# A change to a kernel

A Trainium2 kernel in raw Bass. Each change is traced through the code before it is run; then its result is given, and at the end why.

## The inputs

From the reference program:

~~~python
D_MODEL = 1024
BATCH = 1
SEQ = 1024
DEPTH = 1
DEC_BATCH = 1
DEC_SEQ = 64
PAST_LEN = 1024
CHUNK = 64
QUERY_BLOCK = 128
MIX_WIDTH = D_MODEL
RET_HEADS = 4
RET_HEAD_DIM = MIX_WIDTH // 2 // RET_HEADS
RET_WIDTH = RET_HEADS * RET_HEAD_DIM
RET_ROPE_THETA = 10000.0
ATT_HEADS = 8
ATT_HEAD_DIM = (MIX_WIDTH - RET_WIDTH) // ATT_HEADS
ATT_WIDTH = ATT_HEADS * ATT_HEAD_DIM
ATT_KV_HEADS = 2
ATT_ROT_DIM = ATT_HEAD_DIM // 4
ATT_ROPE_THETA = 500000.0
IDX_HEADS = 8
IDX_DIM = 64
IDX_ROT_DIM = IDX_DIM // 4
MAX_TOPK = 256
NORM_EPS = 1e-6
SPLIT_SIZES = (RET_WIDTH, RET_WIDTH, RET_WIDTH, RET_WIDTH,
               ATT_WIDTH, ATT_KV_HEADS * ATT_HEAD_DIM, ATT_KV_HEADS * ATT_HEAD_DIM, ATT_WIDTH,
               IDX_HEADS * IDX_DIM, IDX_DIM, IDX_HEADS)
D_IN = sum(SPLIT_SIZES)
SPLIT_POINTS = tuple(sum(SPLIT_SIZES[:i + 1]) for i in range(len(SPLIT_SIZES) - 1))
kernel_name = "hybrid_retention_dsa_stream_step"
_drawn_inputs = setup_inputs
def setup_inputs(seed: int = 0) -> dict:
    key = jax.random.key(seed)
    ks = jax.random.split(key, 11)
    f32 = jnp.float32
    return {
        'x_prompt': jax.random.normal(ks[0], (BATCH, SEQ, D_MODEL), f32),
        'x_sample': jax.random.normal(ks[1], (DEC_BATCH, DEC_SEQ, D_MODEL), f32),
        'state_ret': 0.05 * jax.random.normal(ks[2], (DEPTH, DEC_BATCH, RET_HEADS, RET_HEAD_DIM, RET_HEAD_DIM), f32),
        'cache_k': jax.random.normal(ks[3], (DEPTH, DEC_BATCH, PAST_LEN, ATT_KV_HEADS, ATT_HEAD_DIM), f32),
        'cache_v': jax.random.normal(ks[4], (DEPTH, DEC_BATCH, PAST_LEN, ATT_KV_HEADS, ATT_HEAD_DIM), f32),
        'cache_kidx': jax.random.normal(ks[5], (DEPTH, DEC_BATCH, PAST_LEN, IDX_DIM), f32),
        'norm_g': 1.0 + 0.05 * jax.random.normal(ks[6], (DEPTH, D_MODEL), f32),
        'w_in': jax.random.normal(ks[7], (DEPTH, D_MODEL, D_IN), f32) * (D_MODEL ** -0.5),
        'ret_gn_g': 1.0 + 0.05 * jax.random.normal(ks[8], (DEPTH, RET_WIDTH), f32),
        'w_out': jax.random.normal(ks[9], (DEPTH, MIX_WIDTH, D_MODEL), f32) * (MIX_WIDTH ** -0.5),
        'final_g': 1.0 + 0.05 * jax.random.normal(ks[10], (D_MODEL,), f32),
    }
def setup_inputs(seed=0):
    import zlib
    import numpy as np
    out = dict(_drawn_inputs(seed))
    spreads = {}
    factors = {'ret_gn_g': 3.006, 'cache_k': 2.672}
    for name, (base, spread) in spreads.items():
        noise = np.random.default_rng([zlib.crc32(name.encode()), seed]).standard_normal(out[name].shape)
        drawn = base * np.exp(spread * noise) if base else spread * noise
        out[name] = __import__('jax').numpy.asarray(drawn.astype(out[name].dtype))
    for name, factor in factors.items():
        out[name] = (out[name] * factor).astype(out[name].dtype)
    return out
~~~

## The kernel

This version passes the check below. Parts that the changes do not touch are left out, as marked.

~~~python
from contextlib import ExitStack
from math import erf, sqrt
import numpy as np
import concourse.bass as bass
from concourse import mybir
F32 = mybir.dt.float32
F32R = mybir.dt.float32r
BF16 = mybir.dt.bfloat16
ALU = mybir.AluOpType
ACT = mybir.ActivationFunctionType
AX_X = mybir.AxisListType.X
P = 128
D = 1024
KD = D // P
SEQ, DEC, PAST = 1024, 64, 1024
CHUNK = 64
NT = SEQ // P
TILES = NT + 1
SAMPLE = NT
RH, RD = 4, 128
AH, HD, KVH = 8, 64, 2
# ... lines 22 to 26 left out
BW = 512
# ... lines 28 to 45 left out
def groups_of(t):
# ... lines 47 to 53 stand in the diff
    order, last, exps = scores(0) + scores(1) + [("exp", 0, 0)], None, 1
# ... lines 55 to 79 left out
PRODUCTS = 3 * KD
def index_order(t):
    order, steps, done = [], [("index", h, c) for h in range(heads_of(t)) for c in range(len(chunks_of(t)))], 0
    spread = -(-len(steps) * 3 // 4)
    for i, step in enumerate(steps):
        order.append(step)
        if i < spread and t != SAMPLE:
# ... lines 87 to 93 stand in the diff
    if t == SAMPLE:
        order += [("fold", 0, c) for c in range(len(chunks_of(t)))]
# ... lines 96 to 103 stand in the diff
def normal_quantile(share):
# ... lines 105 to 125 left out
    first = (m < DEC) & (n < 2 * DEC)
# ... lines 127 to 151 left out
def hybrid_stream_step(nc, x_prompt, x_sample, state_ret, cache_k, cache_v, cache_kidx, norm_g, w_in,
# ... lines 153 to 155 left out
    xp, xs = x_prompt[0], x_sample[0]
# ... lines 157 to 165 left out
    ks_out, vs_out, is_out = (a[0, 0] for a in (k_s, v_s, kidx_s))
# ... lines 167 to 172 stand in the diff
            size = int(np.prod(shape[1:])) * (2 if dt == BF16 else 4)
            where = place if at is None else at
            t = nc.alloc_sbuf_tensor_at(name, shape, dt, offset=where[0])
            where[0] += (size + 31) // 32 * 32
            return t
        SLOTS = 4
# ... lines 179 to 182 left out
        at = [where_slots + (SLOTS - 1) * w_bytes]
        early = [sb(f"early{g}", [P, EARLY, BW], at=at) for g in range(2)]
        at = [where_slots + (2 * SLOTS - 1) * w_bytes]
        early += [sb(f"early{g}", [P, EARLY, BW], at=at) for g in range(2, 4)]
        STAGES = 3
# ... lines 188 to 200 left out
# ... lines 201 to 208 stand in the diff
        kiT_hi, kiT_lo = (sb(f"kiT_{x}", [P, NK], F32R) for x in ("hi", "lo"))
# ... lines 210 to 233 left out
        at = [phase_start]
# ... lines 235 to 240 left out
        state_s = sb("state_s", [P, RH, RD], at=at)
# ... lines 242 to 247 left out
        mT_hi, mT_lo = (sb(f"mT_{x}", [P, KD, P], F32R, at=at) for x in ("hi", "lo"))
# ... lines 249 to 254 left out
        def sem(name):
            return ctx.enter_context(nc.semaphore(name))
        const_in = sem("const_in")
        x_in = sem("x_in")
# ... lines 259 to 266 left out
# ... lines 267 to 272 stand in the diff
# ... lines 273 to 306 left out
        turn = [0]
        def take(key, b=None):
            if b is None:
                b = turn[0] % (NB - 1)
                turn[0] += 1
            use[key] = (b, uses[b])
            uses[b] += 1
# ... lines 314 to 317 left out
        def take_attention(t):
# ... lines 319 to 326 stand in the diff
                    take((*step, t))
            take(("attended", t), NB - 1)
        def take_rows(t):
            for s in ("iq", "kv"):
                take((s, "A", t))
# ... lines 332 to 338 stand in the diff
# ... lines 339 to 353 left out
            for name, banks in (("turn_ci", 2 * (t == NT - 1)), ("turn_ck", 4 * (t == SAMPLE))):
                for b in range(banks):
# ... lines 356 to 374 stand in the diff
        def of(key):
            return bank[bank_use(key)[0]]
        def wait_filled(eng, key):
            b, n = bank_use(key)
            eng.wait_ge(filled[b], n + 1)
        def wait_drained(eng, key):
            b, n = bank_use(key)
            eng.wait_ge(drained[b], n + 1)
# ... lines 383 to 386 left out
        def fills(key):
# ... lines 388 to 416 stand in the diff
# ... lines 417 to 437 left out
        def turned_heads(t, key, r=slice(0, P)):
# ... lines 439 to 441 left out
        def packed(t, dst, half, r=slice(0, P)):
# ... lines 443 to 447 left out
# ... lines 448 to 471 stand in the diff
                 + [(None, "ci", 0), (None, "ck", 0), (None, "ck", 1)]
                 + slot_items(0, "rk") + slot_items(2, "rv") + slot_items(1, "rg")
                 + slot_items(3, "ag") + slot_items(0, "wo0") + slot_items(2, "wo1"))
        COLS = {"iq": [(C_IQ, 0, BW)], "kv": [(C_IK, 0, HD), (C_AK, HD, 2 * KVH * HD), (C_IW, HD + 2 * KVH * HD, IH)],
                "aq": [(C_AQ, 0, BW)], "rq": [(C_RQ, 0, BW)], "rk": [(C_RK, 0, BW)], "rv": [(C_RV, 0, BW)],
                "rg": [(C_RG, 0, BW)], "ag": [(C_AG, 0, BW)], "wo0": [(0, 0, BW)], "wo1": [(BW, 0, BW)]}
        item_no = {(w, k): i for i, (_, w, k) in enumerate(items)}
# ... lines 479 to 490 left out
        for slot, w, k in items:
# ... lines 492 to 497 left out
        SLOT = {w: slot for slot, w, _ in items}
        WIDTH = {w: sum(c[2] for c in COLS[w]) for w in COLS}
# ... lines 500 to 507 left out
        def _(sp):
            def load(i):
                slot, w, k = items[i]
                buf, (done, _) = raw(i), staged[i]
                if i >= N_EARLY + STAGES:
                    slot2, w2, k2 = items[i - STAGES]
                    if slot2 is None:
                        sp.wait_ge(doubled, DOUBLED[w2, k2])
                    else:
                        sp.wait_ge(w_split, split_no[w2, k2])
                if w == "ci":
                    sp.dma_start(buf[:].rearrange("p (b d) -> p b d", d=HD), ic).then_inc(done, 16)
                elif w == "ck":
                    sp.dma_start(buf[:].rearrange("p (b n) -> p b n", n=P), kc[:, 4 * k:4 * k + 4, :])\
                      .then_inc(done, 16)
                else:
                    rows = wo_rows if w.startswith("wo") else w_rows
                    for src, dst, n in COLS[w]:
                        sp.dma_start(buf[:, dst:dst + n], rows[:, k, src:src + n]).then_inc(done, 16)
            def load_early(w):
                for k in range(0, KD, EARLY):
                    i = item_no[w, k]
                    if i >= 4 * EARLY:
                        _, w2, k2 = items[i - 3 * EARLY - 1]
                        sp.wait_ge(w_split, split_no[w2, k2])
# ... lines 533 to 555 stand in the diff
            sp.dma_start(fold_t[:], fold).then_inc(const_in, 16)
# ... lines 557 to 625 stand in the diff
                    mm = pe.transpose(of(key)[:, j * P:(j + 1) * P], rows[:, j * P:(j + 1) * P], ident[:])
                mm.then_inc(*fills(key))
            def turn_heads(key, row, heads):
# ... lines 629 to 631 left out
                mm.then_inc(*fills(key))
# ... lines 633 to 644 left out
            def index(t):
# ... lines 646 to 651 left out
                for kind, h, c in index_order(t):
                    if kind == "aq":
# ... lines 654 to 660 stand in the diff
# ... lines 661 to 676 left out
            def between(name, t):
# ... lines 678 to 681 left out
                elif name == "turn":
# ... lines 683 to 690 stand in the diff
                if t == SAMPLE:
                    for b in range(4):
                        wait_drained(pe, ("turn_ck", b))
                for kind, h, n in attention_order(t):
# ... lines 695 to 715 left out
                    else:
# ... lines 717 to 727 left out
                        if last:
                            if h == heads_of(t) - 1:
                                mm.then_inc(*fills(("attended", t)))
                            else:
                                mm.then_inc(value_done, 1)
# ... lines 733 to 739 stand in the diff
# ... lines 740 to 752 left out
            def retain(t, st, ahead, first=False):
# ... lines 754 to 781 left out
                wait_drained(pe, ("scores", "R", t))
                key = ("out", "R", t)
                wait_free(pe, key)
                for h in range(RH):
                    out = of(key)[:, h * RD:(h + 1) * RD]
                    pe.matmul(out, rqdT[:, h, :], st[:, h, :], start=True, stop=False)
                    mm = pe.matmul(out, rsT[:, h, :], rv_row[:, h, :], start=False, stop=True)
# ... lines 789 to 822 stand in the diff
                    if t_last and half == 0:
                        turn_mixed(SAMPLE)
# ... lines 825 to 832 stand in the diff
                i = item_no[w, k]
# ... lines 834 to 841 left out
            def hi(key, dst, src=None):
                wait_filled(act, key)
                act.copy(dst, of(key)[:] if src is None else src).then_inc(hi_ready, 1)
# ... lines 845 to 847 left out
            def square_x(t):
                act.wait_ge(x_in, 32 * (t + 1))
# ... lines 850 to 853 left out
            def hi_queries(name, t, dst):
# ... lines 855 to 866 stand in the diff
# ... lines 867 to 922 left out
            for w in ("iq", "kv"):
# ... lines 924 to 930 stand in the diff
# ... lines 931 to 935 left out
            for t in range(TILES):
# ... lines 937 to 965 left out
                else:
# ... lines 967 to 973 stand in the diff
                        hi(("turn_ci", half), kiT_hi[:, half * BW:(half + 1) * BW])
# ... lines 975 to 996 left out
            def square(t):
# ... lines 998 to 1001 left out
                for h in range(RH):
                    ins = act.activation(ro[:, h, :], of(key)[:, h * RD:(h + 1) * RD], ACT.Square,
# ... lines 1004 to 1029 stand in the diff
            for k in range(4):
                round_w("wo0", k)
            def gates(t):
                for half, name in enumerate(("rg", "ag")):
                    key = (name, "O", t)
                    wait_filled(act, key)
                    if not (isinstance(t, int) and t == 0):
                        act.wait_ge(mixed_ready, 2 * t - 1 + half)
                    act.activation(gate[:, half * BW:(half + 1) * BW], of(key)[:], ACT.Silu)\
                       .then_inc(*drains(key))
            def hi_mixed(t):
                for half in range(2):
# ... lines 1042 to 1061 stand in the diff
        def _(dve):
# ... lines 1063 to 1071 left out
            def mean_square(rows, no):
                for half in range(2):
                    ins = dve.bn_stats(stats[:, half, :], rows[:, half * BW:(half + 1) * BW])
                ins.then_inc(stat_done, 1)
                parts = stats[:].rearrange("p a (b c) -> p (a b) c", c=3)
                dve.wait_ge(stat_done, STAT * no + 1)
                dve.tensor_tensor(mean2[:], parts[:, :, 1], parts[:, :, 1], ALU.mult).then_inc(stat_done, 1)
                dve.wait_ge(stat_done, STAT * no + 2)
                dve.scalar_tensor_tensor(out=mean2[:], in0=parts[:, :, 2], scalar=4.0 / D, in1=mean2[:],
                                         op0=ALU.mult, op1=ALU.add).then_inc(stat_done, 1)
                dve.wait_ge(stat_done, STAT * no + 3)
                dve.tensor_reduce(mean_sq[:, 0:1], mean2[:], AX_X, ALU.add).then_inc(stat_done, 1)
# ... lines 1084 to 1094 stand in the diff
                dve.tensor_tensor(dst, of(key)[:] if src is None else src, hi.bitcast(F32), ALU.subtract)\
                   .then_inc(*drains(key))
            def lo_below(t, key, half):
                r = slice(HD, P)
                lo(key, hi_no(*key), packed(t, iqT, half, r), packed(t, iqT, half, r), turned_heads(t, key, r))
# ... lines 1100 to 1109 stand in the diff
                steps[0] += 1
                ins.then_inc(topk_step, 1)
                dve.wait_ge(topk_step, steps[0])
            def add_index(t):
# ... lines 1114 to 1120 stand in the diff
                    key = ("index", h, c, t)
# ... lines 1122 to 1171 left out
            def choose(t):
# ... lines 1173 to 1179 left out
                with dve.If(off > 0):
# ... lines 1181 to 1183 left out
                    with dve.Fori(0, TOPK // 8):
# ... lines 1185 to 1187 left out
                        dve.match_replace(work[:, 0:n], top8[:], work[:, 0:n], TAKEN).then_inc(whole_step, 1)
# ... lines 1189 to 1197 stand in the diff
                    s = slice(t * P, t * P + (DEC if t == SAMPLE else P))
                    n = s.stop - s.start
                    dve.wait_ge(hi_ready, hi_no("turn_kv", "A", t))
# ... lines 1201 to 1207 left out
            def attend(t):
# ... lines 1209 to 1243 left out
                dve.tensor_tensor(ao[:, 0:heads * HD].rearrange("p (h d) -> p h d", d=HD),
                                  of(key)[:, 0:heads * HD].rearrange("p (h d) -> p h d", d=HD),
# ... lines 1246 to 1259 stand in the diff
            for t in range(TILES):
# ... lines 1261 to 1319 left out
            def retain(t, st, length):
                key = ("kv", "R", t)
                wait_filled(dve, key)
                wait_filled(dve, ("out", "R", t))
                for h in range(RH):
                    ins = dve.scalar_tensor_tensor(out=st[:, h, :], in0=st[:, h, :],
                                                   scalar=float(np.exp(LOG_GAMMA[h] * length)),
                                                   in1=of(key)[:, h * RD:(h + 1) * RD], op0=ALU.mult, op1=ALU.add)
                ins.then_inc(*drains(key))
                key = ("out", "R", t)
                dve.wait_ge(squared, t + 1)
                dve.tensor_scalar(group_sq[:], group_sq[:], 1.0 / RD, EPS, ALU.mult, ALU.add).then_inc(ms_ready, 1)
                dve.wait_ge(rstd_ready, power_no("retained", t) + 1)
                for h in range(RH):
                    ins = dve.scalar_tensor_tensor(out=ro[:, h, :], in0=of(key)[:, h * RD:(h + 1) * RD],
                                                   scalar=rstd[:, h:h + 1], in1=gn_t[:, h * RD:(h + 1) * RD],
                                                   op0=ALU.mult, op1=ALU.mult)
                ins.then_inc(*drains(key))
# ... lines 1338 to 1383 stand in the diff
                    s = slice(half_ * BW, (half_ + 1) * BW)
# ... lines 1385 to 1391 left out
            def output(t):
# ... lines 1393 to 1401 left out
                dve.wait_ge(rstd_ready, power_no("y", t) + 1)
                dve.scalar_tensor_tensor(out=y_row[:], in0=y_row[:], scalar=rstd[:, 0:1], in1=fg_t[:],
# ... lines 1404 to 1423 stand in the diff
# ... lines 1424 to 1429 left out
        def _(pool):
            def power(no, width):
                pool.wait_ge(ms_ready, no + 1)
                src = mean_sq[:, 1:2] if width == 1 else group_sq[:]
                pool.tensor_tensor(rstd[:, 0:width], src, cst[:, 8:9].broadcast_to([P, width]), ALU.pow)\
                    .then_inc(rstd_ready, 1)
# ... lines 1436 to 1506 left out
            def double(what, half, row, free):
                i = item_no[what, half]
                pool.wait_ge(*staged[i])
                wait_filled(pool, free)
                pool.tensor_copy(row[:], raw(i)[:].rearrange("p (b d) -> p b d", d=HD).unsqueeze(2)
                                 .broadcast_to([P, AH, 2, HD])).then_inc(doubled, 1)
# ... lines 1513 to 1527 left out
            for t in range(TILES):
# ... lines 1529 to 1535 left out
                if t + 1 < TILES:
                    rotate_iq(t + 1)
# ... lines 1538 to 1544 stand in the diff
                if t == NT - 1:
# ... lines 1546 to 1552 stand in the diff
            store_attended(SAMPLE)
            pool.wait_ge(ao_stored, AO_STORES)
            for dst, src in ((dec_t, decay), (dec_s, decay_sample), (start_t, from_start)):
                pool.dma_start(dst[:].rearrange("p h n -> p (h n)"), src).then_inc(r_const_in, 16)
            pool.dma_start(gn_t[:], gn_row.broadcast_to([P, BW]))\
                .then_inc(r_const_in, 16)
            pool.dma_start(state_s[:], state_ret[0, 0].rearrange("h d e -> d h e")).then_inc(r_const_in, 16)
# ... lines 1560 to 1574 left out
            def store_ro(t):
                wait_drained(pool, ("out", "R", t))
                pool.dma_start(ret_mem[bass.ds(t * P, P), :], ro[:].rearrange("p h d -> p (h d)"))\
# ... lines 1578 to 1590 stand in the diff
            retain_tile(0)
# ... lines 1592 to 1598 stand in the diff
            wait_drained(pool, ("kv", "R", NT - 1))
            pool.dma_start(ret_p[0, 0].rearrange("h d e -> d h e"), state[:]).then_inc(state_stored, 16)
            decay_queries(SAMPLE)
            def load_mix(t):
# ... lines 1603 to 1614 stand in the diff
                    pool.dma_start(y_sample[0], y_row[0:DEC, :]).then_inc(y_stored, 16)
                else:
# ... lines 1617 to 1623 stand in the diff
            pool.dma_start(ret_s[0, 0].rearrange("h d e -> d h e"), state_s[:]).then_inc(state_stored, 16)
            finish(0)
# ... lines 1626 to 1633 stand in the diff
_INS = ["x_prompt", "x_sample", "state_ret", "cache_k", "cache_v", "cache_kidx", "norm_g", "w_in", "ret_gn_g",
# ... lines 1635 to 1652 left out
~~~

## The check

Each version is built for the chip and then run in the instruction-level simulator with its race detector on. The run must end, and the outputs must be finite and agree with the reference within bounds. A version can fail by a data race, a semaphore race, a deadlock, NaN or inf, wrong values, a read of memory that it has not written, or a refusal by the build. The simulator fills memory that was never written with NaN and refuses most reads of bytes that still belong to an earlier tile.

## Change 1, to the kernel above

~~~diff
--- before.py
+++ after.py
@@ -47,7 +47,7 @@
     blocks = [(b, min(P, keys_of(t) - b * P)) for b in range(-(-keys_of(t) // P))]
     return [blocks[i:i + 4] for i in range(0, len(blocks), 4)]
 BETWEEN_HEADS = {1: "kv", 5: "turn"}
-LATE = {(NT - 1, 1): ("aq", SAMPLE), (NT - 1, 2): ("x", TILES)}
+LATE = {(NT - 1, 1): ("aq", SAMPLE)}
 def attention_order(t):
     scores = lambda h: [("score", h, c) for c in range(len(chunks_of(t)))]
     groups = range(len(groups_of(t)))
@@ -87,7 +87,7 @@
             upto = PRODUCTS * (i + 1) // spread
             order.append(("aq", done, upto))
             done = upto
-        if i == spread // 2:
+        if i == spread // 2 and t != SAMPLE:
             order.append(("scale", t + 1, 0))
         if i == spread and t != SAMPLE:
             order.append(("x", t + 1, 0))
@@ -96,8 +96,6 @@
     return order
 def index_steps(t):
     return [step[1:] for step in index_order(t) if step[0] == "index"]
-def x_of(t):
-    return ("A", t) if t < TILES else ("R", 0)
 SMALL = 28 + 2 * TILES
 def searched(t):
     return keys_of(t) > TOPK
@@ -167,6 +165,7 @@
     ks_out, vs_out = (a.rearrange("t h d -> t (h d)") for a in (ks_out, vs_out))
     att_mem = nc.dram_tensor("attended", (TILES * P, BW), F32).ap()
     ret_mem = nc.dram_tensor("retained", (TILES * P, BW), F32).ap()
+    xT_mem = nc.dram_tensor("turned_x", (TILES * P, 2, D), F32).ap()
     with ExitStack() as ctx:
         place = [(nc.sbuf_base + 63) // 32 * 32]
         def sb(name, shape, dt=F32, at=None):
@@ -201,8 +200,9 @@
         x_rstd = sb("x_rstd", [P, 1])
         xin = sb("xin", [P, D])
         x_heads = xin[:].rearrange("p (h a d) -> p h a d", a=2, d=HD)
-        xT_hi = sb("xT_hi", [P, KD, P], F32R)
-        xT_lo = sb("xT_lo", [P, KD, P], F32R)
+        xT = sb("xT", [P, 2, KD, P], F32R)
+        xT_hi, xT_lo = xT[:, 0], xT[:, 1]
+        xT_raw = xT[:].bitcast(F32).rearrange("p a k n -> p a (k n)")
         phase_start = place[0]
         NK = PAST + DEC
         kT = sb("kT", [P, KVH, NK], F32R)
@@ -267,6 +267,9 @@
         ms_ready = sem("ms_ready")
         rstd_ready = sem("rstd_ready")
         xn_ready = sem("xn_ready")
+        xT_stored = sem("xT_stored")
+        xT_in = [sem(f"xT_in{half}") for half in range(2)]
+        xT_half_used = sem("xT_half_used")
         hi_ready = sem("hi_ready")
         rowed = sem("rowed")
         rope_step = sem("rope_step")
@@ -319,8 +322,6 @@
             for step in attention_order(t):
                 if step[:2] == ("between", "turn"):
                     take_turned(step[2])
-                elif step[:2] == ("between", "x"):
-                    take_x(step[2])
                 elif step[0] == "between" and step[1] != "weights":
                     take((step[1], "A", step[2]))
                 elif step[0] in ("score", "turn"):
@@ -332,7 +333,7 @@
             take_turned(t)
         def take_x(t):
             for half in range(2):
-                take((f"x{half}", *x_of(t)))
+                take((f"x{half}", "A", t))
         take_x(0)
         take_rows(0)
         for t in range(TILES):
@@ -356,19 +357,14 @@
                     take((name, b))
         take_attention(SAMPLE)
         base_r = list(uses)
-        for b in (3, 4):
-            base_r[b] -= 1
-        R_BANK = {"q": (0, 0), "k": (1, 0), "v": (2, 0), "x0": (3, 0), "x1": (4, 0), "turn_q": (5, 0),
-                  "turn_k": (6, 0), "kv": (6, 1), "scores": (7, 0), "out": (7, 1)}
-        R_USES = [1, 1, 1, 1, 1, 1, 2, 2]
-        base_o = [b + TILES * u for b, u in zip(base_r, R_USES)]
-        O_BANK = {"rg": 0, "ag": 1, "y1": 2, "x0": 3, "x1": 4, "turn0": 5, "turn1": 6, "y0": 7}
+        R_BANK = {"q": 0, "k": 1, "v": 2, "kv": 3, "out": 4, "turn_q": 5, "turn_k": 6, "scores": 7}
+        base_o = [b + TILES for b in base_r]
+        O_BANK = {"rg": 0, "ag": 1, "y1": 2, "turn0": 5, "turn1": 6, "y0": 7}
         def bank_use(key):
             if isinstance(key[-1], int) and key in use:
                 return use[key]
             if key[-2:-1] == ("R",):
-                b, k = R_BANK[key[0]]
-                return b, base_r[b] + key[-1] * R_USES[b] + k
+                return R_BANK[key[0]], base_r[R_BANK[key[0]]] + key[-1]
             if key[-2:-1] == ("O",):
                 return O_BANK[key[0]], base_o[O_BANK[key[0]]] + key[-1]
             raise KeyError(key)
@@ -388,29 +384,21 @@
             return filled[bank_use(key)[0]], 1
         def drains(key):
             return drained[bank_use(key)[0]], 1
-        R_HI, O_HI = 2, 4
         hi_a = ("turn_iq0", "turn_iq1", "turn_kv")
         hi_order = [(s, 0) for s in ("x0", "x1", *hi_a)]
         for t in range(TILES):
-            hi_order += [(s, t + 1) for s in ("x0", "x1") + hi_a * (t + 1 < TILES)]
+            hi_order += [(s, t + 1) for s in ("x0", "x1", *hi_a) if t + 1 < TILES]
             hi_order += [("turn_aq0", t), ("turn_aq1", t)]
             if t == NT - 1:
                 hi_order += [("ci0", t), ("ci1", t)]
             if t == SAMPLE:
                 hi_order += [(f"ck{b}", t) for b in range(4)]
-        hi_at = {(s, *x_of(t)): i + 1 for i, (s, t) in enumerate(hi_order)}
-        n = len(hi_order) - 2
-        hi_r = n
-        hi_o = hi_r + R_HI * TILES
+        hi_at = {(s, "A", t): i + 1 for i, (s, t) in enumerate(hi_order)}
+        hi_o = len(hi_order)
         def hi_no(s, phase, t):
             if isinstance(t, int) and (s, phase, t) in hi_at:
                 return hi_at[s, phase, t]
-            if phase == "R":
-                return hi_r + t * R_HI + {"x0": 1, "x1": 2}[s]
-            half = int(s[-1])
-            if s.startswith("x"):
-                return hi_o + half + (2 * t + 1 if isinstance(t, int) and t < 2 else O_HI * t - 1)
-            return hi_o + half + (O_HI * t + 3 if isinstance(t, int) and t == SAMPLE else O_HI * t + 5)
+            return hi_o + int(s[-1]) + 2 * t + 1
         index_no, group_no, value_no, n, v = {}, {}, {}, 0, 0
         for t in range(TILES):
             for h, c in index_steps(t):
@@ -448,24 +436,13 @@
         def aq_roped(t):
             return 2 * t + 2
         def stat_no(what, t):
-            if what == "y":
-                return 18 + t if isinstance(t, int) and t >= NT - 1 else 12 + 2 * t
-            if what == "O":
-                return 9 + t if isinstance(t, int) and t < 2 else 7 + 2 * t
-            return t
+            return 1 + t if what == "y" else t
         def power_no(what, t):
-            if what == "y":
-                return 27 + t if isinstance(t, int) and t >= NT - 1 else 21 + 2 * t
-            if what == "O":
-                return 16 + 2 * t
-            if what == "retained":
-                return 3 + 2 * t
-            if what == "R":
-                return t if isinstance(t, int) and t < 2 else 2 * t - 2
-            return t
+            return {"A": 0, "retained": 1, "y": 1 + TILES}[what] + t
+        def spill_no(phase, t):
+            return t + (TILES if phase == "O" else 0)
         R_CONSTS = 16 * 5
         AO_STORES = 16 * (NT + 4)
-        NORM = {"A": 0, "R": TILES, "O": 2 * TILES}
         def slot_items(slot, what):
             return [(slot, what, k) for k in range(KD)]
         items = (slot_items(0, "iq") + slot_items(1, "kv") + slot_items(2, "aq") + slot_items(3, "rq")
@@ -533,23 +510,38 @@
                     for src, dst, n in COLS[w]:
                         sp.dma_start(early[i // EARLY % 4][:, :, dst:dst + n], w_rows[:, k:k + EARLY, src:src + n])\
                           .then_inc(staged[i][0], 16)
-            def load_x(phase, t, wait=True):
-                if wait:
-                    prev = {"A": None, "R": ("x1", "A", SAMPLE), "O": ("x1", "R", SAMPLE)}[phase]
-                    if not (isinstance(t, int) and t == 0):
-                        prev = ("x1", phase, t - 1)
-                    if prev:
-                        wait_filled(sp, prev)
+            def load_x(t):
+                if t:
+                    wait_filled(sp, ("x1", "A", t - 1))
                 for half in range(2):
-                    src = xs if isinstance(t, int) and t == SAMPLE else xp[bass.ds(t * P + half * DEC, DEC), :]
+                    src = xs if t == SAMPLE else xp[t * P + half * DEC:t * P + (half + 1) * DEC, :]
                     sp.dma_start(xin[half * DEC:(half + 1) * DEC, :], src).then_inc(x_in, 16)
+            def store_turned(t):
+                wait_drained(sp, ("x1", "A", t))
+                sp.dma_start(xT_mem[t * P:(t + 1) * P, :, :], xT_raw)\
+                  .then_inc(xT_stored, 16)
+            def load_turned(phase, t):
+                for half in range(2):
+                    if isinstance(t, int) and (phase, t) == ("R", 0):
+                        if half == 0:
+                            wait_filled(sp, ("aq", "A", SAMPLE))
+                            sp.wait_ge(xT_stored, 16 * TILES)
+                    elif half == 0:
+                        sp.wait_ge(xT_half_used, spill_no(phase, t))
+                    elif isinstance(t, int) and t == 0:
+                        wait_filled(sp, ("v", "R", SAMPLE))
+                    else:
+                        wait_filled(sp, ("v" if phase == "R" else "ag", phase, t - 1))
+                    s = slice(half * BW, (half + 1) * BW)
+                    sp.dma_start(xT_raw[:, :, s],
+                                 xT_mem[bass.ds(t * P, P), :, s]).then_inc(xT_in[half], 16)
             def load_y(t):
                 if not (isinstance(t, int) and t == 0):
                     sp.wait_ge(y_stored, 16 * t)
                 for half in range(2):
                     src = xs if isinstance(t, int) and t == SAMPLE else xp[bass.ds(t * P + half * DEC, DEC), :]
                     sp.dma_start(y_row[half * DEC:(half + 1) * DEC, :], src).then_inc(y_in, 16)
-            load_x("A", 0)
+            load_x(0)
             sp.dma_start(cst[:], small).then_inc(const_in, 16)
             sp.dma_start(g_in[:], norm_g).then_inc(const_in, 16)
             sp.dma_start(ident[:], identity).then_inc(const_in, 16)
@@ -557,69 +549,76 @@
             sp.dma_start(rope_t[:], rope_att.rearrange("p (t n) -> p t n", n=2 * ROT)).then_inc(const_in, 16)
             load_early("iq")
             load_early("kv")
-            load_x("A", 1)
+            load_x(1)
             load_early("aq")
             for k in range(STAGES):
                 load(item_no["rq", k])
+            store_turned(0)
             for t in range(2, TILES):
-                load_x("A", t)
+                load_x(t)
                 for i in {4: (27, 28), 5: (29, 30), 6: (31,), 7: (32, 33, 34)}.get(t, ()):
                     load(i)
-            load_x("R", 0)
-            for i in range(item_no["rk", 0], item_no["rg", STAGES]):
+                store_turned(t - 1)
+            store_turned(SAMPLE)
+            for i in range(item_no["rk", 0], item_no["rk", STAGES]):
                 load(i)
-            wait_filled(sp, ("turn_ck", 3))
-            load_x("R", 1)
-            load_x("R", 2)
+            load_turned("R", 0)
+            for i in range(item_no["rk", STAGES], item_no["rg", STAGES]):
+                load(i)
+            load_turned("R", 1)
             for k in range(STAGES, KD):
                 load(item_no["rg", k])
-            with sp.Fori(3, NT) as t:
-                load_x("R", t)
-            load_x("R", SAMPLE)
-            load_x("O", 0)
+            with sp.Fori(2, TILES) as t:
+                load_turned("R", t)
+            load_turned("O", 0)
             for k in range(KD):
                 load(item_no["ag", k])
-            load_x("O", 1)
             load_y(0)
-            for k in range(KD):
+            for k in range(KD - 1):
                 load(item_no["wo0", k])
-            load_x("O", 2)
+            load_turned("O", 1)
+            load(item_no["wo0", KD - 1])
             for k in range(KD):
                 load(item_no["wo1", k])
-            with sp.Fori(3, NT) as t:
-                load_x("O", t)
+            load_turned("O", 2)
+            with sp.Fori(3, TILES) as t:
                 load_y(t - 2)
-            load_x("O", SAMPLE)
-            for t in (NT - 2, NT - 1, SAMPLE):
+                load_turned("O", t)
+            for t in (NT - 1, SAMPLE):
                 load_y(t)
         @block.tensor
         def _(pe):
-            def turn_x(phase, t):
-                pe.wait_ge(xn_ready, NORM[phase] + t + 1)
+            def turn_x(t):
+                pe.wait_ge(xn_ready, t + 1)
                 for half in range(2):
-                    key = (f"x{half}", phase, t)
+                    key = (f"x{half}", "A", t)
                     wait_free(pe, key)
                     for j in range(4):
                         k = 4 * half + j
                         mm = pe.transpose(of(key)[:, j * P:(j + 1) * P], xin[:, k * P:(k + 1) * P], ident[:])
                     mm.then_inc(*fills(key))
-            def product(key, slot, width, hi, lo, w=None, part=(0, PRODUCTS), x=None):
+            def product(key, slot, width, hi, lo, w=None, part=(0, PRODUCTS), x=None, last=False):
                 if part[0] == 0:
                     wait_free(pe, key)
                 out = of(key)[:, 0:width]
                 for i in range(*part):
                     k, which = i // 3, i % 3
                     if x and which == 0 and k % 4 == 0:
-                        wait_drained(pe, (f"{x[0]}{k // 4}", *x[1:]))
+                        if x[0] == "spill":
+                            pe.wait_ge(xT_in[k // 4], 16 * (x[1] + 1))
+                        else:
+                            wait_drained(pe, (f"{x[0]}{k // 4}", *x[1:]))
                     if w and which == 0:
                         pe.wait_ge(w_split, split_no[w, k])
                     mm = pe.matmul(out, (lo if which == 2 else hi)[:, k, :],
                                    (w_lo if which == 1 else w_hi)[slot][:, k, 0:width],
                                    start=(i == 0), stop=(i == PRODUCTS - 1))
+                    if last and i == PRODUCTS // 2 - 1:
+                        mm.then_inc(xT_half_used, 1)
                 if part[1] == PRODUCTS:
                     mm.then_inc(*fills(key))
-            def project(name, w, phase, t, first, part=(0, PRODUCTS), x=None):
-                product((name, phase, t), SLOT[w], WIDTH[w], xT_hi, xT_lo, w if first else None, part, x)
+            def project(name, w, phase, t, first, part=(0, PRODUCTS), x=None, last=False):
+                product((name, phase, t), SLOT[w], WIDTH[w], xT_hi, xT_lo, w if first else None, part, x, last)
             def turn_rows(key, rows, n):
                 wait_free(pe, key)
                 for j in range(n):
@@ -654,7 +653,7 @@
                         project("aq", "aq", "A", t, t == 0, (h, c))
                         continue
                     if kind == "x":
-                        turn_x(*x_of(t + 1))
+                        turn_x(t + 1)
                     if kind == "fold":
                         a, b = chunks_of(t)[c]
                         wait_drained(pe, ("index", heads_of(t) - 1, c, t))
@@ -683,8 +682,6 @@
                     turn_a(t)
                 elif name == "aq":
                     project("aq", "aq", "A", t, False)
-                elif name == "x":
-                    turn_x(*x_of(t))
             def attend(t):
                 for half in range(2):
                     wait_drained(pe, (f"turn_aq{half}", "A", t))
@@ -733,7 +730,7 @@
                         else:
                             mm.then_inc(value_done, 1)
             pe.wait_ge(const_in, 80)
-            turn_x("A", 0)
+            turn_x(0)
             for name in ("iq", "kv", "turn"):
                 between(name, 0)
             for t in range(TILES):
@@ -789,34 +786,30 @@
                 mm.then_inc(*fills(key))
                 ahead[2]()
             def project_r(name, t, first=False):
-                project(name, f"r{name}", "R", t, first, x=("x", "R", t) if name == "q" else None)
+                project(name, f"r{name}", "R", t, first, x=("spill", spill_no("R", t)) if name == "q" else None,
+                        last=(name == "v"))
             def retain_tile(t, first=False):
                 retain(t, state, (lambda: project_r("q", t + 1), lambda: project_r("k", t + 1),
                                   lambda: project_r("v", t + 1)), first)
             for name in "qkv":
                 project_r(name, 0, True)
-            turn_x("R", 1)
             retain_tile(0, True)
-            turn_x("R", 2)
-            with pe.Fori(1, NT - 1) as t:
+            with pe.Fori(1, NT) as t:
                 retain_tile(t)
-                turn_x("R", t + 2)
-            retain_tile(NT - 1)
-            turn_x("O", 0)
-            retain(SAMPLE, state_s, (lambda: project("rg", "rg", "O", 0, True, x=("x", "O", 0)), lambda: None,
-                                     lambda: project("ag", "ag", "O", 0, True)))
-            turn_x("O", 1)
+            def gate_r(t, first=False):
+                project("rg", "rg", "O", t, first, x=("spill", spill_no("O", t)))
+            def gate_a(t, first=False):
+                project("ag", "ag", "O", t, first, last=True)
+            retain(SAMPLE, state_s, (lambda: gate_r(0, True), lambda: None, lambda: gate_a(0, True)))
             def turn_mixed(t):
                 for half in range(2):
                     pe.wait_ge(mixed_ready, 2 * t + half + 1)
                     turn_rows((f"turn{half}", "O", t), mixed[:, half * BW:(half + 1) * BW], 4)
-            def out_tile(t, first=False, gates=True, x=True, t_last=False):
+            def out_tile(t, first=False, gates=True, t_last=False):
                 if gates:
-                    project("rg", "rg", "O", t + 1, False, x=("x", "O", t + 1))
+                    gate_r(t + 1)
                     turn_mixed(t)
-                    project("ag", "ag", "O", t + 1, False)
-                if x:
-                    turn_x("O", t + 2)
+                    gate_a(t + 1)
                 for half in range(2):
                     product((f"y{half}", "O", t), SLOT[f"wo{half}"], BW, mT_hi, mT_lo,
                             f"wo{half}" if first else None, x=("turn", "O", t) if half == 0 else None)
@@ -825,8 +818,8 @@
             out_tile(0, first=True)
             with pe.Fori(1, NT - 1) as t:
                 out_tile(t)
-            out_tile(NT - 1, x=False, t_last=True)
-            out_tile(SAMPLE, gates=False, x=False)
+            out_tile(NT - 1, t_last=True)
+            out_tile(SAMPLE, gates=False)
         @block.scalar
         def _(act):
             def round_w(w, k):
@@ -855,12 +848,14 @@
                 for half in range(2):
                     key = (f"{name}{half}", "A", t)
                     hi(key, packed(t, dst, half), turned_heads(t, key))
-            def hi_x(phase, t):
+            def hi_x(t):
+                if t:
+                    act.wait_ge(xT_stored, 16 * t)
                 for half in range(2):
-                    hi((f"x{half}", phase, t), xT_hi[:, 4 * half:4 * half + 4, :].rearrange("p k n -> p (k n)"))
+                    hi((f"x{half}", "A", t), xT_hi[:, 4 * half:4 * half + 4, :].rearrange("p k n -> p (k n)"))
             def between(name, t):
                 if name == "x":
-                    hi_x(*x_of(t))
+                    hi_x(t)
                 elif name == "aq":
                     key = ("aq", "A", t)
                     wait_filled(act, key)
@@ -924,7 +919,7 @@
                 for k in range(KD):
                     round_w(w, k)
                     if (w, k) == ("iq", 1):
-                        hi_x("A", 0)
+                        hi_x(0)
             between("iq", 0)
             square_x(1)
             between("kv", 0)
@@ -967,7 +962,7 @@
                     for name in ("iq", "kv", "turn"):
                         between(name, 1)
                 hi_queries("turn_aq", t, aqT_hi)
-                if t + 2 <= TILES:
+                if t + 2 < TILES:
                     square_x(t + 2)
                 if t == NT - 1:
                     for half in range(2):
@@ -1004,26 +999,22 @@
                                          accum_out=group_sq[:, h:h + 1])
                 ins.then_inc(squared, 1)
             retained(0)
-            hi_x("R", 1)
             turned(0)
             for k in range(4):
                 round_w("rg", k)
             square(0)
             retained(1)
-            hi_x("R", 2)
             for k in range(4, KD):
                 round_w("rg", k)
             with act.Fori(1, NT - 1) as t:
                 turned(t)
                 square(t)
                 retained(t + 1)
-                hi_x("R", t + 2)
             turned(NT - 1)
             for k in range(4):
                 round_w("ag", k)
             square(NT - 1)
             retained(SAMPLE)
-            hi_x("O", 0)
             for k in range(4, KD):
                 round_w("ag", k)
             turned(SAMPLE)
@@ -1042,20 +1033,15 @@
                     hi((f"turn{half}", "O", t), mT_hi[:, 4 * half:4 * half + 4, :].rearrange("p k n -> p (k n)"))
             square(SAMPLE)
             gates(0)
-            hi_x("O", 1)
             for k in range(4, KD):
                 round_w("wo0", k)
             hi_mixed(0)
             for k in range(KD):
                 round_w("wo1", k)
             gates(1)
-            hi_x("O", 2)
-            with act.Fori(1, NT - 1) as t:
+            with act.Fori(1, NT) as t:
                 hi_mixed(t)
                 gates(t + 1)
-                hi_x("O", t + 2)
-            hi_mixed(NT - 1)
-            gates(SAMPLE)
             wait_filled(act, ("y1", "O", NT - 1))
             hi_mixed(SAMPLE)
         @block.vector
@@ -1084,11 +1070,10 @@
                 dve.wait_ge(stat_done, STAT * no + 4)
                 dve.tensor_scalar(mean_sq[:, 1:2], mean_sq[:, 0:1], 0.25, EPS, ALU.mult, ALU.add)\
                    .then_inc(ms_ready, 1)
-            def normalise(phase, t):
-                n = NORM[phase] + t
-                dve.wait_ge(x_in, 32 * (n + 1))
-                mean_square(xin, stat_no(phase, t))
-                dve.wait_ge(rstd_ready, power_no(phase, t) + 1)
+            def normalise(t):
+                dve.wait_ge(x_in, 32 * (t + 1))
+                mean_square(xin, stat_no("A", t))
+                dve.wait_ge(rstd_ready, power_no("A", t) + 1)
                 dve.tensor_scalar(xin[:], xin[:], rstd[:, 0:1], None, ALU.mult).then_inc(xn_ready, 1)
             def lo(key, hi_index, dst, hi, src=None):
                 dve.wait_ge(hi_ready, hi_index)
@@ -1100,10 +1085,10 @@
             def lo_key(g, s, src):
                 r = slice(HD * (1 - g), HD * (1 - g) + HD)
                 return dve.tensor_tensor(kT[r, g, s], src[r, :], kT[r, g, s].bitcast(F32), ALU.subtract)
-            def lo_x(phase, t):
+            def lo_x(t):
                 for half in range(2):
                     s = slice(4 * half, 4 * half + 4)
-                    lo((f"x{half}", phase, t), hi_no(f"x{half}", phase, t),
+                    lo((f"x{half}", "A", t), hi_no(f"x{half}", "A", t),
                        xT_lo[:, s, :].rearrange("p k n -> p (k n)"), xT_hi[:, s, :].rearrange("p k n -> p (k n)"))
             steps = [0]
             def step(ins):
@@ -1114,7 +1099,7 @@
                 dve.wait_ge(kv_roped, t + 1)
                 for kind, h, c in index_order(t):
                     if kind == "x":
-                        lo_x(*x_of(t + 1))
+                        lo_x(t + 1)
                     if kind != "index":
                         continue
                     a, b = chunks_of(t)[c]
@@ -1189,9 +1174,7 @@
                         dve.wait_ge(whole_step, 2)
                 step(dve.tensor_scalar(bias[:, 0:n], work[:, 0:n], BETWEEN, MASKED, ALU.is_gt, ALU.mult))
             def between(name, t):
-                if name == "x":
-                    lo_x(*x_of(t))
-                elif name == "turn":
+                if name == "turn":
                     for half in range(2):
                         lo_below(t, (f"turn_iq{half}", "A", t), half)
                     key = ("turn_kv", "A", t)
@@ -1246,14 +1229,14 @@
                                   rden[:, 0:heads].unsqueeze(2).broadcast_to([P, heads, HD]), ALU.mult)\
                    .then_inc(*drains(key))
             dve.memset(ones8[:], 1.0).then_inc(ones_ready, 1)
-            normalise("A", 0)
+            normalise(0)
             dve.wait_ge(const_in, 80)
             dve.wait_ge(ones_ready, 1)
             for w, n in (("iq", KD), ("kv", KD), ("aq", 4)):
                 for k in range(n):
                     split_w(w, k)
                     if (w, k) == ("iq", 1):
-                        lo_x("A", 0)
+                        lo_x(0)
             between("turn", 0)
             for k in range(4, KD):
                 split_w("aq", k)
@@ -1338,46 +1321,36 @@
             def retain_tile(t):
                 rotate_q(t + 1)
                 decay_scores(t, dec_t)
-                normalise("R", t + 2)
                 rotate_k(t + 1)
                 retain(t, state, P)
-                lo_x("R", t + 2)
-            normalise("R", 1)
             dve.wait_ge(ao_stored, AO_STORES)
             dve.memset(state[:], 0.0).then_inc(state_zero, 1)
             dve.wait_ge(state_zero, 1)
             rotate_q(0)
             rotate_k(0)
-            lo_x("R", 1)
             dve.wait_ge(r_const_in, R_CONSTS)
             rotate_q(1)
             decay_scores(0, dec_t)
-            normalise("R", 2)
             for k in range(4):
                 split_w("rg", k)
             rotate_k(1)
             retain(0, state, P)
-            lo_x("R", 2)
             for k in range(4, KD):
                 split_w("rg", k)
             with dve.Fori(1, NT - 1) as t:
                 retain_tile(t)
             rotate_q(SAMPLE)
             decay_scores(NT - 1, dec_t)
-            normalise("O", 0)
             rotate_k(SAMPLE)
             for k in range(4):
                 split_w("ag", k)
             retain(NT - 1, state, P)
-            lo_x("O", 0)
             for k in range(4, KD):
                 split_w("ag", k)
             decay_scores(SAMPLE, dec_s)
             for k in range(4):
                 split_w("wo0", k)
-            normalise("O", 1)
             retain(SAMPLE, state_s, DEC)
-            lo_x("O", 1)
             def mix(t):
                 dve.wait_ge(mix_in, 32 * (t + 1))
                 for half_, name in enumerate(("rg", "ag")):
@@ -1404,20 +1377,16 @@
                                          op0=ALU.mult, op1=ALU.mult).then_inc(y_ready, 1)
             def out_tile(t):
                 lo_mixed(t)
-                normalise("O", t + 2)
                 mix(t + 1)
-                lo_x("O", t + 2)
                 output(t)
             dve.wait_ge(fg_in, 16)
             mix(0)
             for k in range(4, KD):
                 split_w("wo0", k)
             lo_mixed(0)
-            normalise("O", 2)
             for k in range(KD):
                 split_w("wo1", k)
             mix(1)
-            lo_x("O", 2)
             output(0)
             with dve.Fori(1, NT - 1) as t:
                 out_tile(t)
@@ -1538,7 +1507,7 @@
                     rotate_kv(t + 1)
                 if t == SAMPLE:
                     rotate_aq(t)
-                    double("ck", 1, x_heads, ("x1", "R", 0))
+                    double("ck", 1, x_heads, ("x1", "A", SAMPLE))
                 if searched(t):
                     pool.wait_ge(far_ready, no + 1)
                     pool.partition_all_reduce(any_far, far, P, bass.bass_isa.ReduceOp.max).then_inc(any_ready, 1)
@@ -1546,7 +1515,7 @@
                     double("ci", 0, q_row, ("turn_iq1", "A", SAMPLE))
                 if t:
                     store_attended(t - 1)
-                if t + 2 <= TILES:
+                if t + 2 < TILES:
                     power_x(t + 2)
                 if t == SAMPLE:
                     pool.dma_start(v_sb[:, 0:NT, :], vc).then_inc(vcache_in, 16)
@@ -1578,13 +1547,11 @@
                     .then_inc(ro_stored, 16)
             def retain_tile(t):
                 decay_queries(t)
-                power(power_no("R", t + 2), 1)
                 decay_rows(t + 1, 0)
                 load_angles(t + 2)
                 power(power_no("retained", t), 4)
                 store_ro(t)
             load_angles(0)
-            power(power_no("R", 1), 1)
             pool.wait_ge(r_const_in, R_CONSTS)
             decay_rows(0, 0)
             load_angles(1)
@@ -1592,7 +1559,6 @@
             with pool.Fori(1, NT - 1) as t:
                 retain_tile(t)
             decay_queries(NT - 1)
-            power(power_no("O", 0), 1)
             decay_rows(SAMPLE, 4)
             power(power_no("retained", NT - 1), 4)
             store_ro(NT - 1)
@@ -1603,12 +1569,10 @@
                 rows = bass.ds(t * P, P)
                 pool.dma_start(mixed[:, 0:BW], ret_mem[rows, :]).then_inc(mix_in, 16)
                 pool.dma_start(mixed[:, BW:D], att_mem[rows, :]).then_inc(mix_in, 16)
-            def finish(t, x=True, more=True):
+            def finish(t, more=True):
                 if more:
                     wait_filled(pool, ("turn1", "O", t))
                     load_mix(t + 1)
-                if x:
-                    power(power_no("O", t + 2), 1)
                 power(power_no("y", t), 1)
                 pool.wait_ge(y_ready, t + 1)
                 if isinstance(t, int) and t == SAMPLE:
@@ -1617,7 +1581,6 @@
                     pool.dma_start(y_prompt[0, bass.ds(t * P, P), :], y_row[:]).then_inc(y_stored, 16)
             pool.wait_ge(ro_stored, 16 * NT)
             load_mix(0)
-            power(power_no("O", 1), 1)
             power(power_no("retained", SAMPLE), 4)
             store_ro(SAMPLE)
             wait_drained(pool, ("kv", "R", SAMPLE))
@@ -1626,8 +1589,8 @@
             with pool.Fori(1, NT - 1) as t:
                 finish(t)
             pool.wait_ge(ro_stored, 16 * TILES)
-            finish(NT - 1, x=False)
-            finish(SAMPLE, x=False, more=False)
+            finish(NT - 1)
+            finish(SAMPLE, more=False)
             pool.wait_ge(y_stored, 16 * TILES)
             pool.wait_ge(state_stored, 32)
             pool.wait_ge(kv_stored, 48 * TILES)
~~~

### Trace

1. Hunks in order, without judgement.
- `LATE` drops the late turn of x; `index_order` drops "scale" for SAMPLE; `x_of` goes.
- `xT_mem` is DRAM, 1152 x 2 x 1024. `xT` [P,2,KD,P] replaces the two xT tensors; `xT_raw` is its F32 view.
- New semaphores are `xT_stored`, `xT_in[0..1]` and `xT_half_used`.
- Bank uses for R become one per key in banks 0-7; `base_o` adds TILES; O loses its x keys.
- `hi_no`, `stat_no` and `power_no` are renumbered; `spill_no` is new.
- SP: `load_x` only for phase A, with `store_turned` and `load_turned` added. Weight loads move around them.
- PE: `product` waits on spill semaphores and increments `xT_half_used`; the R and O turns go.
- ACT: `hi_x(t)` waits for the store; the R and O calls go. DVE loses normalise and lo_x there.
- Pool: powers for R and O go; `double("ck", 1, ...)` waits on `("x1", "A", SAMPLE)`.

2. Layout and operands. `xT_hi = xT[:, 0]` has shape [P,8,128], so `[:, k, :]` is one dim-0 partition walk with 128 elements. `xT_raw[:, :, s]` covers k 0-3 or 4-7 of both hi and lo. The DRAM slice has shape [128,2,512], equal on both sides. Both sides are F32, so the HWDGE queue is asked for no cast. SBUF use is the same 8 KiB per partition. The loaded bits were already written as F32R in phase A, so rounding is preserved. Whether the builder inspects a DMA producer of an F32R matmul operand is not stated by the Trainium skill.

3. Does a store see complete data? `wait_drained(sp, ("x1", "A", t))` is met by DVE's lo for half 1. That lo follows the lo for half 0 and waits on `hi_ready`, so all four pieces are written. SAMPLE's x is loaded into both 64-row halves, so all 128 rows are initialised. Stores are 0, then t-1 for t = 2..8 (1..7), then 8: nine in total, 144 increments.

4. Is a store overtaken by the next tile's writes? `act.wait_ge(xT_stored, 16 * t)` precedes hi_x(t). DVE's lo waits for that hi. Store t cannot be issued before tile t is drained, so only one store is in flight on the semaphore. The Trainium skill's page on DMA warns that two in flight sharing one semaphore can fill each other's count; that does not occur here.

5. Does the new ACT wait form a cycle? For t=4, SP does load_x(4), loads 27 and 28, then store 3. Those loads wait for the splits of items 24 and 25 (rq 0,1). hi_x(4) belongs to index(3) and needs store 3. For t=5 the splits are 26,27; for t=6, 28; for t=7, 29,30,31, ahead of store 6 and hi_x(7). The places where ACT rounds rq are left out; a "weights" step exists in `attention_order`. By `hi_order`, iteration t runs index(t) and then the attention of t-1. Splits 24 and 25 must therefore occur by iteration 2. The load pattern fits two splits per iteration; starting in iteration 2 gives 24-31 by iteration 5, just in time for hi_x(7). Starting in iteration 3 would deadlock. Printed lines do not decide this. For t=8 there is no load between, so that trip is clear.

6. First R load. It waits for `("aq", "A", SAMPLE)` and 144. Are iq and kv of SAMPLE finished with xT? Their turned results precede turn_aq(7) in `hi_order`, while aq of SAMPLE is the late step in attention(7). PE is in order. rk 0..2 loads before it wait on the doubled ci/ck items; Pool doubles ck 1 after `rotate_aq(t)` of SAMPLE, so no new dependency on aq is created.

7. Later loads. R,1: half 0 waits `xT_half_used` >= 1, raised at product 11 of v(0), which is k=3, which=2; all k 0-3 uses of q, k and v are then issued earlier and complete in order. Half 1 waits for filled v(0). R,5 waits 5 and v(4). R,8 waits 8 and v(7). O,0 waits 9 and v(SAMPLE). O,1 waits 10 and ag(0); O,8 waits 17 and ag(7). Increments are nine from v, nine from ag. PE waits 16*(n+1) on each half before q or rg; each half's next load follows that consumption, so counts never mix.

8. SP cycle around ag. DVE splits ag 0..3 before `retain(NT - 1, state, P)`, and the ag loads follow O,0, which waits for v(8). PE issues v(8) after out(7). out(7) needs drained scores(7), done before those splits, and drained out(6). kv(7) needs drained kv(6). None needs retain(7), so v(8) fills.

9. SP around wo0. Loads 0..6 need splits up to wo0 3, which precede retain(SAMPLE) on DVE. O,1 needs ag(0), whose ag loads are complete. Load wo0 7 needs split 4, after mix(0); it sits behind O,1 but mix(0) needs only load_mix(0) and gates(0). O,2 needs ag(1) after turn_mixed(0). In the loop, load_y(t-2) waits for y t-3, while O,t serves out_tile(t-1): independent. load_y covers 0, 1..6, 7, 8.

10. Banks. Eight R keys, each once per tile, so `base_o = b + TILES` holds for every bank. Did the old sharing protect state? The update of state drains kv(t); scores(t+1) are drained by DVE after retain(t), and out(t+1) waits on those, so PE reads the updated state. ACT and DVE on bank 4 are ordered by `squared`; wait_free on out now uses drained out directly.

11. Counts. power: A is 0, retained 1..9, y 10..18; Pool issues retained SAMPLE before finish(0), matching DVE. rstd is protected by `store_ro`'s drained wait and by `y_ready`. stat: A is 0, y 1..9. hi: no calls in R, O starts at `hi_o + 1` and adds two per tile. Correct.

12. xin. Pool overwrites it with ck only after `("x1", "A", SAMPLE)` is filled, the last transposes of x from xin. The removed `wait_filled(sp, ("turn_ck", 3))` protected xin from a reload that no longer exists.

13. Weighing. No certain fault appears. The riskiest access is the half-wise reload of xT, closed by `mm.then_inc(xT_half_used, 1)` and the filled wait. The residual doubt is step 5, a deadlock if the omitted rq rounds start an iteration late, with a builder complaint on F32R a smaller doubt. The load table's fit favours the benign placement, so the forecast is that the version passes.

Verdict before the run: it passes the check (chance of passing: 75 in 100).

### Result

The version passed the check. It also gave the right result on a Trainium2 chip.

## Why change 1 passed

A near version read memory that it had not written, or went out of bounds:

~~~text
RuntimeError: Attempt to read data for sbuf tensor xT_raw_78 (id: 35) accessed memory that's potentially conflicting with
  - xT_hi_79 (line 174, 
~~~

From that version to this one:

~~~diff
--- before.py
+++ after.py
@@ -201,8 +201,7 @@
         xin = sb("xin", [P, D])
         x_heads = xin[:].rearrange("p (h a d) -> p h a d", a=2, d=HD)
-        at = [place[0]]
-        xT_raw = sb("xT_raw", [P, 2, KD, P], at=at)
-        xT_hi = sb("xT_hi", [P, KD, P], F32R)
-        xT_lo = sb("xT_lo", [P, KD, P], F32R)
+        xT = sb("xT", [P, 2, KD, P], F32R)
+        xT_hi, xT_lo = xT[:, 0], xT[:, 1]
+        xT_raw = xT[:].bitcast(F32).rearrange("p a k n -> p a (k n)")
         phase_start = place[0]
         NK = PAST + DEC
@@ -520,5 +519,5 @@
             def store_turned(t):
                 wait_drained(sp, ("x1", "A", t))
-                sp.dma_start(xT_mem[t * P:(t + 1) * P, :, :], xT_raw[:].rearrange("p a k n -> p a (k n)"))\
+                sp.dma_start(xT_mem[t * P:(t + 1) * P, :, :], xT_raw)\
                   .then_inc(xT_stored, 16)
             def load_turned(phase, t):
@@ -535,5 +534,5 @@
                         wait_filled(sp, ("v" if phase == "R" else "ag", phase, t - 1))
                     s = slice(half * BW, (half + 1) * BW)
-                    sp.dma_start(xT_raw[:].rearrange("p a k n -> p a (k n)")[:, :, s],
+                    sp.dma_start(xT_raw[:, :, s],
                                  xT_mem[bass.ds(t * P, P), :, s]).then_inc(xT_in[half], 16)
             def load_y(t):
~~~

`load_turned` and `store_turned` move the bytes that the matmuls read. The place easiest to break is how one DMA names both the `xT_hi` and the `xT_lo` bytes. Here `xT = sb("xT", [P, 2, KD, P], F32R)` is one allocation. `xT_hi, xT_lo = xT[:, 0], xT[:, 1]` and `xT_raw = xT[:].bitcast(F32)...` are views of it, so the DMA touches the tensor that ACT and DVE wrote.

The near version placed a separate tensor `xT_raw` at `at = [place[0]]`, over `xT_hi` and `xT_lo`. Its message refuses a read "for sbuf tensor xT_raw_78" conflicting with "xT_hi_79". The read is likely the first `store_turned`, which reads `xT_raw` after only the other names were written. The rule comes from the message and the stated check: bytes are owned by the tensor that wrote them. No chip run of the near version is shown.

Reuse in time around the store and the reloads is kept by these waits. The first reload, `("R", 0)`, waits for `("aq", "A", SAMPLE)` to be filled and for `xT_stored` to reach `16 * TILES`. Three more serve the store and the later reloads. `act.wait_ge(xT_stored, 16 * t)` holds the next rounding until the store has landed. `mm.then_inc(xT_half_used, 1)` at product 11 (k = 3, the last of half 0) frees half 0 in the last projection that reads it. The filled wait on `v` or `ag` frees half 1. Each `xT_in[half]` gets one load per tile in each of the phases R and O, and the next is issued only after the previous was consumed.

The trace in hindsight. The forecast was right. Step 7 decided it, with steps 3 and 4: nine `v` and nine `ag` increments cover `spill_no` 1 to 17, and nine stores give 144. The aliasing that broke the near version was never raised as a risk; step 1 only notes that "`xT_raw` is its F32 view", and step 2 checks its shape and dtype. Step 5 rested on left-out lines: "Starting in iteration 3 would deadlock" stayed open, and the run ending settles that no such cycle exists. Step 8 also leans on left-out waits in `retain`. For this DMA from `xT_mem` into `xT_raw`, the F32R doubt of step 2 is settled for the build, simulator and chip by the result; whether the builder inspects such a producer is not shown.

To carry over. When a raw Bass change spills and reloads on-chip data through another dtype, check that the DMA's operand is a view of the tensor the engines write and not a second tensor at the same offset. Then count the waits that free each half before its reload.
